# Expert-job row fetch and result save in the MoE loop: moved from the GpSimd DMA queue to the ScalarE queue, with the save handshake reduced to one semaphore

A Trainium2 kernel in raw Bass, reviewed for correctness before it was run.

## The reference

~~~python
import jax, jax.numpy as jnp
from jax import lax
import numpy as np
D_MODEL = 1024
BATCH = 1
SEQ = 256
DEPTH = 2
N_A = DEPTH // 2
N_B = DEPTH - N_A
N_DENSE = (DEPTH + 1) // 2
N_MOE = DEPTH // 2
HEAD_DIM = 128
N_HEADS_A = D_MODEL // HEAD_DIM
N_KV_HEADS_A = 2
GROUP_A = N_HEADS_A // N_KV_HEADS_A
N_IDX_HEADS = 8
IDX_DIM = 64
MAX_TOPK = 256
N_HEADS_B = D_MODEL // HEAD_DIM
ROPE_THETA = 500000.0
ROT_FRAC = 4
Q_BLOCK = 128
NORM_EPS = 1e-6
D_FF = 2816
N_EXPERTS = 8
TOP_K_EXPERTS = 2
A_Q = N_HEADS_A * HEAD_DIM
A_K = N_KV_HEADS_A * HEAD_DIM
A_V = N_KV_HEADS_A * HEAD_DIM
A_QI = N_IDX_HEADS * IDX_DIM
A_KI = IDX_DIM
A_WI = N_IDX_HEADS
A_IN = A_Q + A_K + A_V + A_QI + A_KI + A_WI
A_SPLITS = (A_Q, A_Q + A_K, A_Q + A_K + A_V, A_Q + A_K + A_V + A_QI, A_Q + A_K + A_V + A_QI + A_KI)
KV_B = 2 * N_HEADS_B * HEAD_DIM
kernel_name = "yoco_dsa_stickbreaking_moe_block"
def rms_norm(x, w):
    xf = x.astype(jnp.float32)
    y = xf * lax.rsqrt(jnp.mean(xf * xf, axis=-1, keepdims=True) + NORM_EPS)
    return (y * w.astype(jnp.float32)).astype(x.dtype)
def partial_rope(x, pos):
    d = x.shape[-1]
    r = d // ROT_FRAC
    half = r // 2
    inv = ROPE_THETA ** (-jnp.arange(half, dtype=jnp.float32) * 2.0 / r)
    ang = pos.astype(jnp.float32)[:, None] * inv[None, :]
    shape = (1, pos.shape[0]) + (1,) * (x.ndim - 3) + (half,)
    cos = jnp.cos(ang).reshape(shape).astype(x.dtype)
    sin = jnp.sin(ang).reshape(shape).astype(x.dtype)
    x1, x2, rest = x[..., :half], x[..., half:r], x[..., r:]
    return jnp.concatenate([x1 * cos - x2 * sin, x2 * cos + x1 * sin, rest], axis=-1)
def swiglu(u, w_gate_up, w_down):
    g, up = jnp.split(u @ w_gate_up, 2, axis=-1)
    return (jax.nn.silu(g) * up) @ w_down
def dsa_attention(h, norm_w, w_in, q_norm_w, k_norm_w, w_out):
    B, S, _ = h.shape
    topk = min(MAX_TOPK, S // 4)
    pos = jnp.arange(S)
    u = rms_norm(h, norm_w)
    q, k, v, qi, ki, wi = jnp.split(u @ w_in, A_SPLITS, axis=-1)
    q = q.reshape(B, S, N_KV_HEADS_A, GROUP_A, HEAD_DIM)
    k = k.reshape(B, S, N_KV_HEADS_A, HEAD_DIM)
    v = v.reshape(B, S, N_KV_HEADS_A, HEAD_DIM)
    q = partial_rope(rms_norm(q, q_norm_w), pos)
    k = partial_rope(rms_norm(k, k_norm_w), pos)
    qi = partial_rope(qi.reshape(B, S, N_IDX_HEADS, IDX_DIM), pos)
    ki = partial_rope(ki[:, :, None, :], pos)[:, :, 0, :]
    wi = wi * (N_IDX_HEADS ** -0.5)
    s_idx = jnp.arange(S)
    scale = HEAD_DIM ** -0.5
    gather = jax.vmap(lambda kb, ib: kb[ib])
    def block(i):
        start = i * Q_BLOCK
        t = start + jnp.arange(Q_BLOCK)
        qb = lax.dynamic_slice_in_dim(q, start, Q_BLOCK, axis=1)
        qib = lax.dynamic_slice_in_dim(qi, start, Q_BLOCK, axis=1)
        wib = lax.dynamic_slice_in_dim(wi, start, Q_BLOCK, axis=1)
        causal = s_idx[None, :] <= t[:, None]
        rel = jax.nn.relu(jnp.einsum('bqhd,bsd->bqhs', qib, ki).astype(jnp.float32) * (IDX_DIM ** -0.5))
        score = jnp.einsum('bqhs,bqh->bqs', rel, wib.astype(jnp.float32))
        score = jnp.where(causal[None], score, -jnp.inf)
        _, sel = lax.top_k(score, topk)
        sel_valid = sel <= t[None, :, None]
        k_sel = gather(k, sel)
        v_sel = gather(v, sel)
        logits = jnp.einsum('bqhgd,bqkhd->bqhgk', qb, k_sel).astype(jnp.float32) * scale
        logits = jnp.where(sel_valid[:, :, None, None, :], logits, -jnp.inf)
        p = jax.nn.softmax(logits, axis=-1).astype(v.dtype)
        o = jnp.einsum('bqhgk,bqkhd->bqhgd', p, v_sel)
        return o.reshape(B, Q_BLOCK, A_Q)
    o = lax.map(block, jnp.arange(S // Q_BLOCK))
    o = jnp.transpose(o, (1, 0, 2, 3)).reshape(B, S, A_Q)
    return o @ w_out
def stick_breaking_attention(h, norm_w, w_q, w_out, k_sb, v_sb):
    B, S, _ = h.shape
    u = rms_norm(h, norm_w)
    q = (u @ w_q).reshape(B, S, N_HEADS_B, HEAD_DIM)
    s_idx = jnp.arange(S)
    scale = HEAD_DIM ** -0.5
    def block(i):
        start = i * Q_BLOCK
        t = start + jnp.arange(Q_BLOCK)
        qb = lax.dynamic_slice_in_dim(q, start, Q_BLOCK, axis=1)
        strict = (s_idx[None, :] < t[:, None])[None, None]
        z = jnp.einsum('bqhd,bshd->bhqs', qb, k_sb).astype(jnp.float32) * scale
        log_beta = jax.nn.log_sigmoid(z)
        log_keep = jnp.where(strict, jax.nn.log_sigmoid(-z), 0.0)
        after = lax.cumsum(log_keep, axis=3, reverse=True) - log_keep
        a = jnp.where(strict, jnp.exp(log_beta + after), 0.0)
        o = jnp.einsum('bhqs,bshd->bqhd', a.astype(v_sb.dtype), v_sb)
        return o.reshape(B, Q_BLOCK, N_HEADS_B * HEAD_DIM)
    o = lax.map(block, jnp.arange(S // Q_BLOCK))
    o = jnp.transpose(o, (1, 0, 2, 3)).reshape(B, S, N_HEADS_B * HEAD_DIM)
    return o @ w_out
def moe_ffn(u, router_w, w_gate_up, w_down):
    B, S, D = u.shape
    tok = u.reshape(B * S, D)
    logits = (tok @ router_w).astype(jnp.float32)
    top_vals, top_idx = lax.top_k(logits, TOP_K_EXPERTS)
    gates = jax.nn.softmax(top_vals, axis=-1)
    dense_gates = jnp.sum(jax.nn.one_hot(top_idx, N_EXPERTS, dtype=jnp.float32) * gates[..., None], axis=1)
    y = jnp.zeros_like(tok)
    for e in range(N_EXPERTS):
        y = y + dense_gates[:, e:e + 1].astype(tok.dtype) * swiglu(tok, w_gate_up[e], w_down[e])
    return y.reshape(B, S, D)
def setup_inputs(seed: int = 0) -> dict:
    key = jax.random.key(seed)
    ks = iter(jax.random.split(key, 32))
    def w(shape, fan_in):
        return jax.random.normal(next(ks), shape, jnp.float32) * (fan_in ** -0.5)
    def gain(shape):
        return 1.0 + 0.02 * jax.random.normal(next(ks), shape, jnp.float32)
    return {
        "x": jax.random.normal(next(ks), (BATCH, SEQ, D_MODEL), jnp.float32),
        "a_norm_w": gain((N_A, D_MODEL)),
        "a_w_in": w((N_A, D_MODEL, A_IN), D_MODEL),
        "a_q_norm_w": gain((N_A, HEAD_DIM)),
        "a_k_norm_w": gain((N_A, HEAD_DIM)),
        "a_w_out": w((N_A, A_Q, D_MODEL), A_Q),
        "kv_norm_w": gain((D_MODEL,)),
        "kv_w": w((D_MODEL, KV_B), D_MODEL),
        "b_norm_w": gain((N_B, D_MODEL)),
        "b_w_q": w((N_B, D_MODEL, N_HEADS_B * HEAD_DIM), D_MODEL),
        "b_w_out": w((N_B, N_HEADS_B * HEAD_DIM, D_MODEL), N_HEADS_B * HEAD_DIM),
        "ffn_norm_w": gain((DEPTH, D_MODEL)),
        "dense_w_gate_up": w((N_DENSE, D_MODEL, 2 * D_FF), D_MODEL),
        "dense_w_down": w((N_DENSE, D_FF, D_MODEL), D_FF),
        "moe_router_w": w((N_MOE, D_MODEL, N_EXPERTS), D_MODEL),
        "moe_w_gate_up": w((N_MOE, N_EXPERTS, D_MODEL, 2 * D_FF), D_MODEL),
        "moe_w_down": w((N_MOE, N_EXPERTS, D_FF, D_MODEL), D_FF),
    }
def reference(x, a_norm_w, a_w_in, a_q_norm_w, a_k_norm_w, a_w_out, kv_norm_w, kv_w,
              b_norm_w, b_w_q, b_w_out, ffn_norm_w, dense_w_gate_up, dense_w_down,
              moe_router_w, moe_w_gate_up, moe_w_down):
    B, S, _ = x.shape
    h = x
    k_sb = v_sb = None
    for l in range(DEPTH):
        if l < N_A:
            h = h + dsa_attention(h, a_norm_w[l], a_w_in[l], a_q_norm_w[l], a_k_norm_w[l], a_w_out[l])
        else:
            j = l - N_A
            h = h + stick_breaking_attention(h, b_norm_w[j], b_w_q[j], b_w_out[j], k_sb, v_sb)
        u = rms_norm(h, ffn_norm_w[l])
        if l % 2 == 0:
            h = h + swiglu(u, dense_w_gate_up[l // 2], dense_w_down[l // 2])
        else:
            m = l // 2
            h = h + moe_ffn(u, moe_router_w[m], moe_w_gate_up[m], moe_w_down[m])
        if l == N_A - 1:
            kv = rms_norm(h, kv_norm_w) @ kv_w
            k_sb, v_sb = jnp.split(kv, 2, axis=-1)
            k_sb = k_sb.reshape(B, S, N_HEADS_B, HEAD_DIM)
            v_sb = v_sb.reshape(B, S, N_HEADS_B, HEAD_DIM)
    return h
_drawn_inputs = setup_inputs
def setup_inputs(seed=0):
    import zlib
    import numpy as np
    out = dict(_drawn_inputs(seed))
    spreads = {}
    factors = {'a_q_norm_w': 3.475, 'a_k_norm_w': 3.697, 'kv_norm_w': 2.736, 'b_norm_w': 3.362}
    for name, (base, spread) in spreads.items():
        noise = np.random.default_rng([zlib.crc32(name.encode()), seed]).standard_normal(out[name].shape)
        drawn = base * np.exp(spread * noise) if base else spread * noise
        out[name] = __import__('jax').numpy.asarray(drawn.astype(out[name].dtype))
    for name, factor in factors.items():
        out[name] = (out[name] * factor).astype(out[name].dtype)
    return out
~~~

## The kernel before

This version passed the check below.

Parts that the change does not touch are left out, as marked.

~~~python
import concourse.bass as bass
from concourse import mybir
from concourse.alu_op_type import AluOpType as ALU
from contextlib import ExitStack
P = 128
TOK = 256
NT = TOK // P
DM = 1024
KD = DM // P
HD = 128
NH = 8
NKV = 2
GROUP = NH // NKV
IH, ID = 8, 64
A_IN = 2120
C_K, C_V, C_QI, C_KI, C_WI = 1024, 1280, 1536, 2048, 2112
TOPK = 64
F = 2816
FSTEP = 256
STEPS = F // FSTEP
NEXP = 8
SLOTS = 96
CHUNKS = -(-TOK // SLOTS)
JOBS = NEXP * CHUNKS
RING = 4
EPS = 1e-6
SCALE = HD ** -0.5
NOT_CAUSAL = -1.0e38
TAKEN = -2.0e38
MASKED = -1.0e30
STRICT_BOUND = 2.0 ** 100
NO_SLOT = -1.0e4
K_ID, K_BEFORE, K_UPTO, K_ONES, K_IMASK, K_SLOT, K_COS, K_SIN = 0, 128, 256, 384, 512, 768, 864, 896
K_EPS, K_ROW, K_TOKEN = 928, 929, 945
K_HD_EPS = 947
K_END = 948
NORM_A, NORM_F0, NORM_F1, NORM_KV, NORM_B = range(5)
T_IN, T_OUT, T_DENSE = 0, 5, 7
T_BQ, T_BK, T_BV, T_BO = T_DENSE + STEPS, T_DENSE + STEPS + 2, T_DENSE + STEPS + 4, T_DENSE + STEPS + 6
T_MOE = T_BO + 2
E_COLS = (1024, 1024, 768)
GROUPS = len(E_COLS)
E_UP = 4 * GROUPS
I_COLS, I_HALF = 584, 292
IN_TILES = {2: ((0, 256), (C_K, 256)), 3: ((256, 512),), 4: ((768, 256), (C_V, 256))}
def program(nc, x, a_norm_w, a_w_in, a_q_norm_w, a_k_norm_w, a_w_out, kv_norm_w, kv_w, b_norm_w,
# ... lines 47 to 49 left out
    ACT = mybir.ActivationFunctionType
    AX = mybir.AxisListType
    ctx = ExitStack()
    with ctx:
        def sb(name, shape, dt=f32):
            return ctx.enter_context(nc.sbuf_tensor(name, shape, dt))
        def sem(name):
            return ctx.enter_context(nc.semaphore(name))
        up_ring = sb("up_ring", [P, RING, 4096])
        dn_ring = sb("dn_ring", [P, RING, 2048])
        with nc.sbuf_tensor("up_more0", [P, 4096], f32) as up_more0:
            pass
        up_hi = sb("up_hi", [P, 2, 2048], f32r)
        with nc.sbuf_tensor("up_more1", [P, 4096], f32) as up_more1:
            pass
        up_lo = sb("up_lo", [P, 2, 2048], f32r)
        with nc.sbuf_tensor("dn_more", [P, 2, 2048], f32) as dn_more:
# ... lines 67 to 73 left out
        with nc.sbuf_tensor("e_mem", [P, 4096], f32) as e_mem:
# ... lines 75 to 94 left out
        rt = sb("rt", [P, 10, NT, NEXP])
        slot_of = sb("slot_of", [P, NT, JOBS + 1])
        gate_of = sb("gate_of", [P, NT, JOBS + 1])
        n_last_job = sb("n_last_job", [P, 1], i32)
        rows_f = sb("rows_f", [P, 8, NT, NEXP])
        rows_i = sb("rows_i", [P, 2, NT], i32)
        tick = sb("tick", [1, 1])[:, :]
        rows_x = sb("rows_x", [P, 2, NT], i32)
        x_rows = nc.dram_tensor("x_rows", (JOBS * SLOTS, DM), f32, kind="Internal").ap()
        y_rows = nc.dram_tensor("y_rows", (JOBS * SLOTS, DM), f32, kind="Internal").ap()
# ... lines 105 to 161 left out
        route_T = work[0:NEXP, 0:TOK]
        m_y = q_flat[0:SLOTS, 0:DM]
        m_u = q_flat[:, DM:DM + KD * SLOTS]
        m_u_now = work[:, 768:768 + KD * SLOTS]
        m_hT = e_mem[:, 768:768 + GROUPS * 768].rearrange("p (g c) -> p g c", g=GROUPS)
        y_first = u
        m_x = u[:, 0, 0:768]
        m_xT = e_mem[:, 768 + GROUPS * 768:2 * 768 + GROUPS * 768]
        y_second = up_ring[:, T_MOE % RING, 0:NT * DM].rearrange("p (t c) -> p t c", t=NT)
        pair = [ctx.enter_context(nc.psum_tensor(f"pair{i}", [P, 1024], f32)) for i in range(4)]
# ... lines 172 to 200 left out
        o_ps, o_h, o_l = sem("o_ps"), sem("o_h"), sem("o_l")
        res_ps = sem("res_ps")
        dve_chain = sem("dve_chain")
        silu_done, hid_raw, hid_h, hid_l = sem("silu_done"), sem("hid_raw"), sem("hid_h"), sem("hid_l")
        bk_sb, bq_sb = sem("bk_sb"), sem("bq_sb")
        z_ps, z_abs, z_exp, z_log = sem("z_ps"), sem("z_abs"), sem("z_exp"), sem("z_log")
        sp_done, kept_ps, stick_done, stick_consts = sem("sp_done"), sem("kept_ps"), sem("stick_done"), sem("stick_consts")
        v_ps, v_sb = sem("v_ps"), sem("v_sb")
        hT_ps, hT_act, hT_dve = sem("hT_ps"), sem("hT_act"), sem("hT_dve")
        routeT_ps, routeT_act, routeT_dve, total_ps = sem("routeT_ps"), sem("routeT_act"), sem("routeT_dve"), sem("total_ps")
        route_ps, route_top, route_exp, sel_done = sem("route_ps"), sem("route_top"), sem("route_exp"), sem("sel_done")
        rank_ps, jobs_known = sem("rank_ps"), sem("jobs_known")
        first_gather, first_u_act, first_u_dve = sem("first_gather"), sem("first_u_act"), sem("first_u_dve")
        e_silu, e_raw, e_hT = sem("e_silu"), sem("e_raw"), sem("e_hT")
        e_y_act, e_y_dve = sem("e_y_act"), sem("e_y_dve")
        e_pick, e_pickT, e_pickT_sb = sem("e_pick"), sem("e_pickT"), sem("e_pickT_sb")
        e_up_in = [sem(f"e_up_in{n}") for n in range(2)]
        e_dn_in = [sem(f"e_dn_in{n}") for n in range(2)]
        e_gather, e_u, e_u_now = sem("e_gather"), sem("e_u"), sem("e_u_now")
        e_y_left = sem("e_y_left")
        e_scatter, e_added, out_done = sem("e_scatter"), sem("e_added"), sem("out_done")
        y_out, y_saved, tick_done, tick_last = sem("y_out"), sem("y_saved"), sem("tick_done"), sem("tick_last")
        y_zero, y_cleared = sem("y_zero"), sem("y_cleared")
        y_in_first = [sem(f"y_in_first{t}") for t in range(NT)]
        y_in_second = [sem(f"y_in_second{t}") for t in range(NT)]
        row_step = sem("row_step")
        u_ready, x_cleared, x_out, m_x_in, x_free = (sem(n) for n in ("u_ready", "x_cleared", "x_out", "m_x_in", "x_free"))
        block = ctx.enter_context(nc.Block())
        def up_tile(n, cols=512):
            return up_ring[:, n % RING, 0:KD * cols].rearrange("p (k c) -> p k c", k=KD)
        def index_tile(half):
            return up_ring[:, half, 0:4 * I_COLS].rearrange("p (k c) -> p k c", k=4)
        def expert_slot(i):
            return i % E_UP % E_RING
        def expert_tile(i):
            s = expert_slot(i)
            return up_ring[:, (T_MOE + s) % RING, :] if s < RING else (up_more0, up_more1)[s - RING][:, :]
        def expert_cols(i):
            cols = E_COLS[i % E_UP // 4]
            return expert_tile(i)[:, 0:4 * cols].rearrange("p (k c) -> p k c", k=4)
        def expert_in(i):
            s = expert_slot(i)
            return up_in[(T_MOE + s) % RING] if s < RING else e_up_in[s - RING]
# ... lines 244 to 280 left out
        E_DN_RING = RING + 2
        E_RING = RING + 2
        FIRST = 3
        DN_LATE = 2
        E_DN_LATE = 4
        THIRD = SLOTS // 3
# ... lines 287 to 294 left out
        def raw_piece(n, cols=512):
            tile, part = tile_part(n)
            return up_ring[:, tile % RING, 4 * cols * part:4 * cols * (part + 1)]
        def softmax_part(g):
            i0, n, t, ps = ((0, 4, 0, bank[4]), (0, 4, 1, pair[1]), (4, 2, 0, bank[5]), (4, 2, 1, bank[6]),
# ... lines 300 to 303 left out
        def _(sp):
            for t in range(NT):
                sp.dma_start(h[:, t, :], x[0, P * t:P * t + P, :]).then_inc(x_in[t], 16)
            def columns(n, w, *blocks):
                if n >= RING:
                    sp.wait_ge(*((up_used, 2 * (n - RING + 1)) if n - RING < T_OUT else (up_l, split_end(n - RING))))
                src = w.rearrange("(k p) c -> p k c", p=P)
                cols, at = sum(size for _, size in blocks), 0
                for c0, size in blocks:
                    sp.dma_start(up_tile(n, cols)[:, :, at:at + size], src[:, :, c0:c0 + size]).then_inc(up_in[n % RING], 16)
                    at += size
            for half, k0, k1, arrived in ((0, 0, 2, idx_first), (0, 2, 4, up_in[0]), (1, 0, 4, up_in[1])):
                rows = slice(512 * half + P * k0, 512 * half + P * k1)
                sp.dma_start(index_tile(half)[:, k0:k1, :],
                             a_w_in[0, rows, C_QI:C_QI + I_COLS].rearrange("(k p) c -> p k c", p=P)).then_inc(arrived, 16)
# ... lines 319 to 348 left out
            def expert_up(i, e):
                g, c0 = i // 4, sum(E_COLS[:i // 4])
                for part in range(2):
                    k = 4 * (i % 2) + 2 * part
                    src = eup[bass.ds(e, 1), :, k:k + 2, i % 4 // 2, c0:c0 + E_COLS[g]]
                    sp.dma_start(expert_cols(i)[:, 2 * part:2 * part + 2, :], src.rearrange("e p k c -> (e p) k c"))\
                      .then_inc(expert_in(i), 16)
            def expert_dn(m, e):
                src = edn[bass.ds(e, 1), :, m, :]
                sp.dma_start(expert_dn_tile(m), src.rearrange("e p c -> (e p) c")).then_inc(expert_dn_in(m), 16)
            sp.wait_ge(dn_used, 2 * STEPS)
            expert_dn(0, 0)
# ... lines 361 to 374 left out
            def job(k, e, next_e, first=False, last=False):
                for i in range(E_RING, E_UP + E_RING):
                    if i < E_UP or not last:
                        sp.wait_ge(up_used, tile_done(i - E_RING, k))
                        expert_up(i % E_UP, e if i < E_UP else next_e)
                    m = i - E_DN_LATE
                    if m < STEPS and not (first and m < E_DN_RING):
                        sp.wait_ge(dn_used, job_free(m, k))
                        expert_dn(m, e)
                    if STEPS <= m < STEPS + 2 and not last:
                        sp.wait_ge(dn_used, job_free(m - STEPS, k + 1))
                        expert_dn(m - STEPS, next_e)
            job(0, 0, 1, first=True)
            with sp.Fori(1, NEXP - 1) as k:
                job(k, k, k + 1)
            sp.wait_ge(jobs_known, 1)
            last_job = sp.value_load(n_last_job[0:1, 0:1], min_val=NEXP - 1, max_val=JOBS - 1)
            with sp.If(last_job > NEXP - 1):
                for c in range(1, CHUNKS):
                    job(c * NEXP - 1, NEXP - 1, 0)
                    with sp.Fori(0, NEXP - 1) as e:
                        job(e + c * NEXP, e, e + 1)
            job(last_job, NEXP - 1, None, last=True)
            for half in range(2):
                for t in range(NT):
                    c = slice(512 * half, 512 * half + 512)
                    sp.wait_ge(e_added, NT * half + t + 1)
                    sp.dma_start(out[0, P * t:P * t + P, c], h[:, t, c]).then_inc(out_done, 16)
            sp.wait_ge(out_done, 16 * 2 * NT)
        @block.tensor
        def _(pe):
# ... lines 406 to 423 left out
            def token_columns(n, t, ps, cols=512, o_before=None):
                hi, lo = (buffer(b, n, 4 * cols).rearrange("p (k c) -> p k c", k=4) for b in (up_hi, up_lo))
                for j in range(4):
                    if j % 2 == 0 and o_before is not None:
                        pe.wait_ge(o_l, o_before + j // 2 + 1)
                    k = 4 * tile_part(n)[1] + j
# ... lines 430 to 760 left out
            def gather_first():
                pe.wait_ge(e_pick, 1)
                for k in range(KD):
# ... lines 764 to 767 left out
                    if k % 2 == 1:
                        mm.then_inc(first_gather if k < KD - 1 else e_gather, 1)
            def on_third(out, a, w, place, start, stop):
                return pe.matmul(out, a, w, start=start, stop=stop, tile_position=(0, THIRD * place), skip_group_check=True)
            def part_of(v, place):
                return v[THIRD * place:THIRD * place + THIRD, :]
            def expert_up(k, i):
# ... lines 775 to 801 left out
            def expert_dn(k, i):
# ... lines 803 to 805 left out
                if i == 0:
                    pe.wait_ge(e_y_act, k + 1)
                    pe.wait_ge(e_y_dve, k + 1)
                w = expert_dn_tile(i).rearrange("p (b n) -> p b n", b=2)
                thirds = [[hidden_third(i, f, n) for n in range(3)] for f in range(2)]
# ... lines 811 to 845 left out
            def scatter_last(k):
                pe.wait_ge(e_pickT_sb, 1)
                pe.wait_ge(e_y_left, k + 1)
                for t in range(NT):
                    pe.matmul((pair[2], pair[0])[t][:, 0:512], m_pickT[:, P * t:P * t + P], m_y[:, 0:512], start=True, stop=True)\
                      .then_inc(e_scatter, 1)
                pe.wait_ge(e_y_act, k + 2)
                pe.wait_ge(e_y_dve, k + 2)
                for t in range(NT):
                    pe.matmul((pair[2], pair[0])[t][:, 512:1024], m_pickT[:, P * t:P * t + P], m_y[:, 512:1024], start=True, stop=True)\
# ... lines 856 to 872 left out
        def _(act):
# ... lines 874 to 892 left out
            def squares_half(n, half):
                for t in range(NT):
                    if n == 0:
                        act.wait_ge(x_in[t], 16)
                    else:
                        act.wait_ge(h_done, 4 * (n - 1) + NT * half + t + 1)
                    c = slice(512 * half, 512 * half + 512)
                    act.activation(u[:, t, c], h[:, t, c], ACT.Square, scale=DM ** -0.5,
                                   accum_out=mean_sq[:, n, t, half:half + 1]).then_inc(sumsq, 1)
# ... lines 902 to 917 left out
            def output_part(n, ps):
                act.wait_ge(o_ps, n + 1)
                for part in range(2):
                    c = 4 * (n % 2) + 2 * part
                    copy(uT_hi[:, c:c + 2, :], pair[ps][:, 512 * part:512 * part + 512].rearrange("p (i t) -> p i t", i=2))\
                        .then_inc(o_h, 1)
            act.wait_ge(warm_set, 1)
# ... lines 925 to 954 left out
            def relu_scores(n):
                act.wait_ge(idx_qk, n + 1)
                for odd in range(2):
                    ps = bank[(4, 6, 4)[n] + odd]
                    if n == 0:
                        dst, src = rel0[:, odd:8:2, :], ps.rearrange("p (i s) -> p i s", i=4)
                    else:
                        dst, src = rel1[:, 4 * (n - 1) + odd:4 * n:2, :], ps.rearrange("p (i s) -> p i s", i=2)
                    act.activation(dst, src, ACT.Relu, scale=ID ** -0.5).then_inc(rel_done, 1)
            def heads_T(n, ps):
                act.wait_ge(qk_T, n + 1)
# ... lines 966 to 983 left out
            for half in range(2):
                c = slice(4 * half, 4 * half + 4)
                copy(uT_hi[:, c, :], uT_in[:, c, :]).then_inc(in_h, 1)
            up_piece(4)
# ... lines 988 to 1127 left out
            for b, known in ((0, first_u_act), (2, e_u_now)):
                act.wait_ge(first_gather, b + 1)
                for k in (2 * b, 2 * b + 1):
                    c = slice(SLOTS * k, SLOTS * k + SLOTS)
                    e = copy(m_u_now[:, c], bank[gather_bank[b]][:, SLOTS * (k % 2):SLOTS * (k % 2) + SLOTS],
                             nw[:, KD * NORM_F1 + k:KD * NORM_F1 + k + 1])
                e.then_inc(known, 1)
            act.wait_ge(route_top, 1)
            for t in range(NT):
                e = act.activation(rt[:, 6, t, :], rt[:, 0, t, :], ACT.Exp, bias=rt[:, 9, t, 2:3], scale=rs[:, 3, t:t + 1])
            e.then_inc(route_exp, 1)
            def gathered(k):
                act.wait_ge(e_u, k + 1)
                act.wait_ge(up_used, tile_done(-1, k))
                copy(m_u_now, m_u).then_inc(e_u_now, 1)
            def silu_step(k, g, first=False):
                act.wait_ge(up_used, tile_done(4 * g + 1, k))
                if not first:
                    act.wait_ge(e_hT, group_done(g - 1, k))
                cols = hidden_cols(g)
                act.activation(m_hid[:, 0:3 * cols].rearrange("p (n c) -> p n c", n=3),
                               gate_ps[:, 0:768].rearrange("p (n c) -> p n c", n=3)[:, :, 0:cols], ACT.Silu).then_inc(e_silu, 1)
            def result(k):
                act.wait_ge(dn_used, job_piece(STEPS, STEPS - 1, 1, k))
                act.wait_ge(y_saved, k + 1)
                copy(m_y[:, 0:512], bank[2][0:SLOTS, :]).then_inc(e_y_left, 1)
                copy(m_y[0:32, 768:1024], bank[2][96:128, 0:256])
                copy(m_y[32:64, 768:1024], bank[2][96:128, 256:512]).then_inc(e_y_act, 1)
            def iteration(k, i, last=False):
                if i == E_UP and not last:
                    gathered(k + 1)
                if i % 4 == 1 and (i < E_UP or not last):
                    silu_step(k + i // E_UP, i % E_UP // 4)
                if i == STEPS - 1 + E_DN_LATE:
                    result(k)
                if i == 7 and last:
                    act.wait_ge(e_pickT, 1)
                    copy(m_pickT, bank[5][0:SLOTS, 0:TOK]).then_inc(e_pickT_sb, 1)
            def job(k, last=False):
                act.activation(one_out[:, :], ones[0:1, 0:1], ACT.Silu)
                for i in range(FIRST, E_UP + FIRST):
                    iteration(k, i, last)
            silu_step(0, 0, first=True)
            with act.Fori(0, NEXP - 1) as k:
                job(k)
            act.wait_ge(jobs_known, 1)
            last_job = act.value_load(n_last_job[0:1, 0:1], min_val=NEXP - 1, max_val=JOBS - 1)
            with act.If(last_job > NEXP - 1):
                with act.Fori(NEXP - 1, JOBS - 1) as k:
                    job(k)
            job(last_job, last=True)
        @block.gpsimd
        def _(pool):
            pool.wait_ge(ident_in, 16)
            pool.tensor_copy(ident_r, ident).then_inc(tables_set, 1)
            pool.wait_ge(consts_in, 16)
            pool.wait_ge(qkw_in, 32)
# ... lines 1185 to 1187 left out
            pool.wait_ge(logits_ps, 6)
            pool.memset(m_y, 0.0).then_inc(y_zero, 1)
            pool.wait_ge(y_zero, 1)
            pool.wait_ge(up_used, 2 * (T_DENSE + 3))
            def clear(rows, first, end, done):
                pool.dma_start(rows[first * SLOTS:end * SLOTS, :].rearrange("(j s) c -> s j c", s=SLOTS),
                               m_y.unsqueeze(1).to_broadcast([SLOTS, end - first, DM])).then_inc(done, 16)
            clear(y_rows, NEXP - 1, JOBS, y_cleared)
            clear(x_rows, 1, 12, x_cleared)
            clear(x_rows, 12, JOBS, x_cleared)
            pool.wait_ge(dn_used, 2 * STEPS)
            pool.memset(minus_ones, -1.0)
            pool.tensor_copy(ident_r, ident).then_inc(stick_consts, 1)
            pool.tensor_scalar(not_strict, upto, STRICT_BOUND, None, ALU.mult).then_inc(stick_consts, 1)
            steps = [0]
            def then_next(ins):
                steps[0] += 1
                ins.then_inc(row_step, 1)
                pool.wait_ge(row_step, steps[0])
            def folded(v):
                for n in (4, 2, 1):
                    then_next(pool.tensor_tensor(v[:, :, 0:n], v[:, :, 0:n], v[:, :, n:2 * n], ALU.add))
                return v[:, :, 0:1]
            pool.memset(tick, 0.0).then_inc(y_saved, 1)
            def fetch(j):
                for place in range(4):
                    part = slice(THIRD * place, THIRD * place + THIRD)
                    src = x_rows[bass.ds(j * SLOTS, SLOTS), 256 * place:256 * place + 256]
                    pool.dma_start(m_x[part, :].rearrange("t (n c) -> t n c", n=3),
                                   src.rearrange("(n t) c -> t n c", n=3)).then_inc(m_x_in, 16)
            pool.wait_ge(jobs_known, 1)
            rank, routed, gate, misc = rt[:, 3], rt[:, 5], rt[:, 7], rt[:, 9]
            row, second, first_row, second_row, gate1, gate2, kept, spare = (rows_f[:, j] for j in range(8))
            then_next(pool.tensor_tensor(row, rank, expert_row, ALU.add))
            for c in range(1, CHUNKS):
                then_next(pool.tensor_scalar(spare, rank, SLOTS * c - NO_SLOT, float((NEXP - 1) * SLOTS), ALU.is_ge, ALU.mult))
                then_next(pool.tensor_tensor(row, row, spare, ALU.add))
            then_next(pool.tensor_scalar(second, second, 2.0, None, ALU.is_ge))
            then_next(pool.tensor_tensor(second, second, routed, ALU.mult))
            then_next(pool.tensor_tensor(spare, routed, second, ALU.subtract))
            then_next(pool.tensor_tensor(first_row, row, spare, ALU.mult))
            then_next(pool.tensor_tensor(second_row, row, second, ALU.mult))
            then_next(pool.tensor_tensor(gate1, gate, spare, ALU.mult))
            then_next(pool.tensor_tensor(gate2, gate, second, ALU.mult))
            first_row, second_row = (folded(v) for v in (first_row, second_row))
            then_next(pool.tensor_scalar(rows_x[:, 0, :].unsqueeze(2), first_row, NO_SLOT, None, ALU.add))
            then_next(pool.tensor_scalar(rows_x[:, 1, :].unsqueeze(2), second_row, NO_SLOT, None, ALU.add))
            pool.wait_ge(u_ready, NT)
            pool.wait_ge(x_cleared, 32)
            for which in range(2):
                for t in range(NT):
                    pool.indirect_dma_start(x_rows, bass.IndirectOffsetOnAxis(rows_x[:, which, t:t + 1], 0), u[:, t, :], None)\
                        .then_inc(x_out, 16)
            gate1, gate2 = (folded(v) for v in (gate1, gate2))
            then_next(pool.tensor_scalar(spare[:, 0, 0:1], misc[:, 0, 6:7], float(SLOTS), float((NEXP - 1) * SLOTS) - NO_SLOT,
                                         ALU.mult, ALU.add))
            then_next(pool.tensor_scalar(kept[:, :, 0:1], second_row, spare[:, 0, 0:1], None, ALU.is_lt))
            then_next(pool.tensor_tensor(gate2, gate2, kept[:, :, 0:1], ALU.mult))
            then_next(pool.tensor_tensor(second_row, second_row, first_row, ALU.subtract))
            then_next(pool.tensor_tensor(second_row, second_row, kept[:, :, 0:1], ALU.mult))
            then_next(pool.tensor_tensor(second_row, second_row, first_row, ALU.add))
            then_next(pool.tensor_scalar(rows_i[:, 0, :].unsqueeze(2), first_row, NO_SLOT, None, ALU.add))
            then_next(pool.tensor_scalar(rows_i[:, 1, :].unsqueeze(2), second_row, NO_SLOT, None, ALU.add))
            pool.wait_ge(x_out, 16 * 2 * NT)
            def save(k):
                pool.wait_ge(y_saved, k + 1)
                pool.wait_ge(x_free, k + 1)
                pool.tensor_tensor(tick, tick, tick, ALU.mult).then_inc(tick_done, 1)
                fetch(k + 1)
                pool.wait_ge(e_y_act, k + 2)
                pool.wait_ge(e_y_dve, k + 2)
                pool.dma_start(y_rows[bass.ds(k * SLOTS, SLOTS), :], m_y).then_inc(y_out, 16)
                pool.wait_ge(tick_done, k + 1)
                pool.wait_ge(y_out, 16 * k + 16)
                pool.tensor_tensor(tick, tick, tick, ALU.mult).then_inc(y_saved, 1)
            with pool.Fori(0, NEXP - 1) as k:
                save(k)
            last_job = pool.value_load(n_last_job[0:1, 0:1], min_val=NEXP - 1, max_val=JOBS - 1)
            with pool.If(last_job > NEXP - 1):
                with pool.Fori(NEXP - 1, JOBS - 1) as k:
                    save(k)
            pool.wait_ge(y_saved, last_job + 1)
            pool.wait_ge(x_free, last_job + 1)
            pool.tensor_tensor(tick, tick, tick, ALU.mult).then_inc(tick_last, 1)
            for t in range(NT):
                pool.indirect_dma_start(y_first[:, t, :], None, y_rows, bass.IndirectOffsetOnAxis(rows_i[:, 0, t:t + 1], 0))\
                    .then_inc(y_in_first[t], 16)
            pool.wait_ge(up_used, tile_done(E_RING, last_job))
            pool.wait_ge(tick_last, 1)
            pool.tensor_tensor(tick, tick, tick, ALU.mult)
            for t in range(NT):
                pool.indirect_dma_start(y_second[:, t, :], None, y_rows, bass.IndirectOffsetOnAxis(rows_i[:, 1, t:t + 1], 0))\
                    .then_inc(y_in_second[t], 16)
        @block.vector
        def _(dve):
            marks = [0]
            def mark(ins):
                marks[0] += 1
                ins.then_inc(dve_chain, 1)
                return marks[0]
            def reads(n):
                dve.wait_ge(dve_chain, n)
            def rstd(n, t):
# ... lines 1291 to 1322 left out
            def output_part(n, ps):
                for part in range(2):
                    dve.wait_ge(o_h, 2 * n + part + 1)
                    c = slice(4 * (n % 2) + 2 * part, 4 * (n % 2) + 2 * part + 2)
                    dve.tensor_tensor(uT_lo[:, c, :], pair[ps][:, 512 * part:512 * part + 512].rearrange("p (i t) -> p i t", i=2),
                                      uT_hi[:, c, :].bitcast(f32), ALU.subtract).then_inc(o_l, 1)
            def add_half(tile0, first_bank, res0, half):
                for t in range(NT):
                    if t == 0:
                        dve.wait_ge(res_ps, res0 + half + 1)
                    else:
                        dve.wait_ge(up_used, 2 * tile0 + 3 + half)
                    c = slice(512 * half, 512 * half + 512)
                    dve.tensor_tensor(h[:, t, c], h[:, t, c], bank[first_bank + 2 * half + t], ALU.add).then_inc(h_done, 1)
            def rope(v, half, tables):
# ... lines 1338 to 1368 left out
            for half in range(2):
                c = slice(4 * half, 4 * half + 4)
                dve.wait_ge(in_h, half + 1)
                dve.tensor_tensor(uT_lo[:, c, :], uT_in[:, c, :], uT_hi[:, c, :].bitcast(f32), ALU.subtract).then_inc(in_l, 1)
# ... lines 1373 to 1514 left out
            for half in range(2):
                for t in range(NT):
                    c = slice(512 * half, 512 * half + 512)
                    if (t, half) != (1, 1):
                        dve.wait_ge(down_done, NT * half + t + 1)
# ... lines 1520 to 1570 left out
            def stream_T(half):
                dve.wait_ge(hT_ps, 2 * half + 2)
                dve.tensor_copy(h_T[:, 4 * half:4 * half + 4, P:TOK], bank[5 + 2 * half].rearrange("p (j c) -> p j c", j=4))\
                   .then_inc(hT_dve, 1)
            dve.memset(slot_of[:, :, JOBS:JOBS + 1], NO_SLOT).then_inc(e_y_act, 1)
            dve.memset(gate_of[:, :, 0:1], 0.0).then_inc(e_y_dve, 1)
            stream_T(0)
            add_half(T_BO, 0, 2, 1)
# ... lines 1579 to 1607 left out
            def pick(j):
                for t in range(NT):
                    last = dve.tensor_scalar(m_pick[:, t, :], slot_no, slot_of[:, t, bass.ds(j, 1)], None, ALU.is_equal)
                last.then_inc(e_pick, 1)
            slots = [dve.tensor_scalar(slot_of[:, :, NEXP * c:NEXP * (c + 1)], rank, NO_SLOT - SLOTS * c, None, ALU.add)
# ... lines 1613 to 1618 left out
            def first_slots(b):
                dve.wait_ge(*((first_gather, b + 1) if b < 3 else (e_gather, 1)))
                for k in (2 * b, 2 * b + 1):
                    c = slice(SLOTS * k, SLOTS * k + SLOTS)
                    e = dve.tensor_scalar(m_u_now[:, c], bank[gather_bank[b]][:, SLOTS * (k % 2):SLOTS * (k % 2) + SLOTS],
                                          nw[:, KD * NORM_F1 + k:KD * NORM_F1 + k + 1], None, ALU.mult)
# ... lines 1625 to 1632 left out
            def gathered(k):
                dve.wait_ge(m_x_in, 64 * k)
                dve.transpose(m_xT.rearrange("p (b t) -> p b t", t=THIRD), m_x.rearrange("p (b c) -> p b c", c=THIRD))\
                   .then_inc(x_free, 1)
                dve.wait_ge(x_free, k + 1)
                dve.wait_ge(e_u_now, k)
                w = nw[:, KD * NORM_F1:KD * (NORM_F1 + 1)].unsqueeze(1).unsqueeze(3).to_broadcast([P, 3, KD, THIRD])
                dve.tensor_tensor(m_u.rearrange("p (k n t) -> p n k t", n=3, t=THIRD),
                                  m_xT.rearrange("p (n k t) -> p n k t", n=3, t=THIRD), w, ALU.mult).then_inc(e_u, 1)
            def add_saved(rows_in, rows, which, t):
                dve.wait_ge(rows_in[t], 16)
                reads(mark(dve.scalar_tensor_tensor(h[:, t, :], rows[:, t, :], rows_f[:, which, t, 0:1], h[:, t, :], ALU.mult, ALU.add)))
            def add_scattered(k, half):
                for t in range(NT):
                    c = slice(512 * half, 512 * half + 512)
                    dve.wait_ge(e_scatter, NT * half + t + 1)
                    dve.scalar_tensor_tensor(h[:, t, c], (pair[2], pair[0])[t][:, c], gate_of[:, t, bass.ds(k + 1, 1)], h[:, t, c],
                                             ALU.mult, ALU.add).then_inc(e_added, 1)
            def hidden_step(k, g):
                cols = hidden_cols(g)
                dve.wait_ge(e_silu, group_done(g, k))
                dve.wait_ge(up_used, tile_done(4 * g + 3, k))
                v = m_hid[:, 0:3 * cols].rearrange("p (n c) -> p n c", n=3)
                dve.tensor_tensor(v, v, up_ps[:, 0:768].rearrange("p (n c) -> p n c", n=3)[:, :, 0:cols], ALU.mult).then_inc(e_raw, 1)
                dve.wait_ge(e_raw, group_done(g, k))
                dve.transpose(m_hT[:, g, 0:3 * cols].rearrange("p (m b t) -> p m b t", b=2, t=THIRD),
                              m_hid[:, 0:3 * cols].rearrange("p (m c b) -> p m b c", b=2, c=THIRD)).then_inc(e_hT, 1)
            def result(k):
                dve.wait_ge(dn_used, job_piece(STEPS, STEPS, 0, k))
                dve.wait_ge(y_saved, k + 1)
                dve.tensor_copy(m_y[:, 512:768], bank[3][0:SLOTS, 0:256])
                dve.tensor_copy(m_y[64:96, 768:1024], bank[3][96:128, 0:256]).then_inc(e_y_dve, 1)
            def iteration(k, i, last=False):
                if i % 4 == 3 and i < E_UP:
                    hidden_step(k, i // 4)
                if i == STEPS - 1 + E_DN_LATE:
                    result(k)
                if i == 3 and last:
                    dve.wait_ge(e_gather, 1)
                    pick(k)
                if i == 9 and not last:
                    gathered(k + 1)
                if last and i in (7, 8):
                    add_saved(y_in_first, y_first, 4, i - 7)
                if last and i in (9, 10):
                    add_saved(y_in_second, y_second, 5, i - 9)
            def job(k, last=False):
                for i in range(FIRST, E_UP + FIRST):
                    iteration(k, i, last)
            def late_routing():
                for t in range(NT):
                    dve.tensor_scalar(u[:, t, :].rearrange("p (q k c) -> p k q c", q=4, c=THIRD),
                                      h[:, t, :].rearrange("p (k q c) -> p k q c", q=4, c=THIRD),
                                      rs[:, 3, t:t + 1], None, ALU.mult).then_inc(u_ready, 1)
                dve.wait_ge(first_u_dve, 2)
                reads(mark(dve.tensor_scalar(misc[:, 0, 6:7], misc[:, 0, 5:6], float(SLOTS), float(JOBS - NEXP),
                                             ALU.is_gt, ALU.mult)))
                for t in range(NT):
                    last = dve.tensor_tensor_scan(rows_f[:, 1, t, :], ones[:, 0:NEXP], routed[:, t, :], 0.0, ALU.mult, ALU.add)
                last.then_inc(x_free, 1)
                dve.tensor_scalar(n_last_job[:, :], misc[:, 0, 6:7], float(NEXP - 1), None, ALU.add).then_inc(e_u, 1)
                dve.wait_ge(route_exp, 1)
# ... lines 1695 to 1701 left out
            late_routing()
            with dve.Fori(0, NEXP - 1) as k:
                job(k)
            dve.wait_ge(jobs_known, 1)
            last_job = dve.value_load(n_last_job[0:1, 0:1], min_val=NEXP - 1, max_val=JOBS - 1)
            with dve.If(last_job > NEXP - 1):
                with dve.Fori(NEXP - 1, JOBS - 1) as k:
                    job(k)
            job(last_job, last=True)
            add_scattered(last_job, 0)
            add_scattered(last_job, 1)
def shape_constants():
    import numpy as np
    c = np.zeros((P, K_END), np.float32)
    r = np.arange(P)
# ... lines 1717 to 1725 left out
    c[:, K_ROW:K_ROW + NT * NEXP] = SLOTS * np.tile(np.arange(NEXP), NT)
# ... lines 1727 to 1731 left out
_INS = ["x", "a_norm_w", "a_w_in", "a_q_norm_w", "a_k_norm_w", "a_w_out", "kv_norm_w", "kv_w", "b_norm_w",
        "b_w_q", "b_w_out", "ffn_norm_w", "dense_w_gate_up", "dense_w_down", "moe_router_w",
        "moe_w_gate_up", "moe_w_down"]
def kernel(**inputs):
    import numpy as np
    import concourse.bacc as bacc
    from concourse.bass_utils import run_bass_kernel_spmd
    nc = bacc.Bacc("TRN2", target_bir_lowering=False, num_devices=1)
    arrays = {f"in_{name}": np.ascontiguousarray(inputs[name]) for name in _INS}
    arrays["in_consts"] = shape_constants()
    args = [nc.dram_tensor(name, a.shape, mybir.dt.from_np(a.dtype), kind="ExternalInput").ap()
            for name, a in arrays.items()]
    args.append(nc.dram_tensor("out_0", (1, TOK, DM), mybir.dt.float32, kind="ExternalOutput").ap())
# ... lines 1745 to 1747 left out
~~~

## The change

Each MoE job has to fetch the next job's token rows from `x_rows` into `m_x` and store its finished rows from `m_y` to `y_rows`. The change issues both transfers from the ScalarE instruction stream, so hardware generates their descriptors and GpSimd no longer runs a per-job loop. The relay through `y_saved` and `tick_done` goes away. ScalarE and VectorE now wait directly on `y_out`, which a GpSimd memset seeds with 16 so that job 0 may write `m_y` without a previous save.

~~~diff
--- before.py
+++ after.py
@@ -218,9 +218,9 @@
         e_dn_in = [sem(f"e_dn_in{n}") for n in range(2)]
         e_gather, e_u, e_u_now = sem("e_gather"), sem("e_u"), sem("e_u_now")
         e_y_left = sem("e_y_left")
         e_scatter, e_added, out_done = sem("e_scatter"), sem("e_added"), sem("out_done")
-        y_out, y_saved, tick_done, tick_last = sem("y_out"), sem("y_saved"), sem("tick_done"), sem("tick_last")
+        y_out, tick_last = sem("y_out"), sem("tick_last")
         y_zero, y_cleared = sem("y_zero"), sem("y_cleared")
         y_in_first = [sem(f"y_in_first{t}") for t in range(NT)]
         y_in_second = [sem(f"y_in_second{t}") for t in range(NT)]
         row_step = sem("row_step")
@@ -1148,19 +1148,35 @@
                 act.activation(m_hid[:, 0:3 * cols].rearrange("p (n c) -> p n c", n=3),
                                gate_ps[:, 0:768].rearrange("p (n c) -> p n c", n=3)[:, :, 0:cols], ACT.Silu).then_inc(e_silu, 1)
             def result(k):
                 act.wait_ge(dn_used, job_piece(STEPS, STEPS - 1, 1, k))
-                act.wait_ge(y_saved, k + 1)
+                act.wait_ge(y_out, 16 * k + 16)
                 copy(m_y[:, 0:512], bank[2][0:SLOTS, :]).then_inc(e_y_left, 1)
                 copy(m_y[0:32, 768:1024], bank[2][96:128, 0:256])
                 copy(m_y[32:64, 768:1024], bank[2][96:128, 256:512]).then_inc(e_y_act, 1)
+            def fetch(j):
+                act.wait_ge(x_out, 16 * 2 * NT)
+                act.wait_ge(x_free, j)
+                for place in range(4):
+                    part = slice(THIRD * place, THIRD * place + THIRD)
+                    src = x_rows[bass.ds(j * SLOTS, SLOTS), 256 * place:256 * place + 256]
+                    act.dma_start(m_x[part, :].rearrange("t (n c) -> t n c", n=3),
+                                  src.rearrange("(n t) c -> t n c", n=3)).then_inc(m_x_in, 16)
+            def save(k):
+                act.wait_ge(e_y_act, k + 2)
+                act.wait_ge(e_y_dve, k + 2)
+                act.dma_start(y_rows[bass.ds(k * SLOTS, SLOTS), :], m_y).then_inc(y_out, 16)
             def iteration(k, i, last=False):
+                if i == FIRST and not last:
+                    fetch(k + 1)
                 if i == E_UP and not last:
                     gathered(k + 1)
                 if i % 4 == 1 and (i < E_UP or not last):
                     silu_step(k + i // E_UP, i % E_UP // 4)
                 if i == STEPS - 1 + E_DN_LATE:
                     result(k)
+                    if not last:
+                        save(k)
                 if i == 7 and last:
                     act.wait_ge(e_pickT, 1)
                     copy(m_pickT, bank[5][0:SLOTS, 0:TOK]).then_inc(e_pickT_sb, 1)
             def job(k, last=False):
@@ -1207,15 +1223,9 @@
             def folded(v):
                 for n in (4, 2, 1):
                     then_next(pool.tensor_tensor(v[:, :, 0:n], v[:, :, 0:n], v[:, :, n:2 * n], ALU.add))
                 return v[:, :, 0:1]
-            pool.memset(tick, 0.0).then_inc(y_saved, 1)
-            def fetch(j):
-                for place in range(4):
-                    part = slice(THIRD * place, THIRD * place + THIRD)
-                    src = x_rows[bass.ds(j * SLOTS, SLOTS), 256 * place:256 * place + 256]
-                    pool.dma_start(m_x[part, :].rearrange("t (n c) -> t n c", n=3),
-                                   src.rearrange("(n t) c -> t n c", n=3)).then_inc(m_x_in, 16)
+            pool.memset(tick, 0.0).then_inc(y_out, 16)
             pool.wait_ge(jobs_known, 1)
             rank, routed, gate, misc = rt[:, 3], rt[:, 5], rt[:, 7], rt[:, 9]
             row, second, first_row, second_row, gate1, gate2, kept, spare = (rows_f[:, j] for j in range(8))
             then_next(pool.tensor_tensor(row, rank, expert_row, ALU.add))
@@ -1247,27 +1257,10 @@
             then_next(pool.tensor_tensor(second_row, second_row, kept[:, :, 0:1], ALU.mult))
             then_next(pool.tensor_tensor(second_row, second_row, first_row, ALU.add))
             then_next(pool.tensor_scalar(rows_i[:, 0, :].unsqueeze(2), first_row, NO_SLOT, None, ALU.add))
             then_next(pool.tensor_scalar(rows_i[:, 1, :].unsqueeze(2), second_row, NO_SLOT, None, ALU.add))
-            pool.wait_ge(x_out, 16 * 2 * NT)
-            def save(k):
-                pool.wait_ge(y_saved, k + 1)
-                pool.wait_ge(x_free, k + 1)
-                pool.tensor_tensor(tick, tick, tick, ALU.mult).then_inc(tick_done, 1)
-                fetch(k + 1)
-                pool.wait_ge(e_y_act, k + 2)
-                pool.wait_ge(e_y_dve, k + 2)
-                pool.dma_start(y_rows[bass.ds(k * SLOTS, SLOTS), :], m_y).then_inc(y_out, 16)
-                pool.wait_ge(tick_done, k + 1)
-                pool.wait_ge(y_out, 16 * k + 16)
-                pool.tensor_tensor(tick, tick, tick, ALU.mult).then_inc(y_saved, 1)
-            with pool.Fori(0, NEXP - 1) as k:
-                save(k)
             last_job = pool.value_load(n_last_job[0:1, 0:1], min_val=NEXP - 1, max_val=JOBS - 1)
-            with pool.If(last_job > NEXP - 1):
-                with pool.Fori(NEXP - 1, JOBS - 1) as k:
-                    save(k)
-            pool.wait_ge(y_saved, last_job + 1)
+            pool.wait_ge(y_out, 16 * last_job + 16)
             pool.wait_ge(x_free, last_job + 1)
             pool.tensor_tensor(tick, tick, tick, ALU.mult).then_inc(tick_last, 1)
             for t in range(NT):
                 pool.indirect_dma_start(y_first[:, t, :], None, y_rows, bass.IndirectOffsetOnAxis(rows_i[:, 0, t:t + 1], 0))\
@@ -1658,9 +1651,9 @@
                 dve.transpose(m_hT[:, g, 0:3 * cols].rearrange("p (m b t) -> p m b t", b=2, t=THIRD),
                               m_hid[:, 0:3 * cols].rearrange("p (m c b) -> p m b c", b=2, c=THIRD)).then_inc(e_hT, 1)
             def result(k):
                 dve.wait_ge(dn_used, job_piece(STEPS, STEPS, 0, k))
-                dve.wait_ge(y_saved, k + 1)
+                dve.wait_ge(y_out, 16 * k + 16)
                 dve.tensor_copy(m_y[:, 512:768], bank[3][0:SLOTS, 0:256])
                 dve.tensor_copy(m_y[64:96, 768:1024], bank[3][96:128, 0:256]).then_inc(e_y_dve, 1)
             def iteration(k, i, last=False):
                 if i % 4 == 3 and i < E_UP:
~~~

## The check

The check is the build for the chip, then a run in the instruction-level simulator with its race detector on. The run must end, and the outputs must be finite and agree with the reference within bounds. The ways it can end:

A. it passes
B. a data race: two accesses to the same memory (SBUF, PSUM or DRAM) that nothing orders, a PSUM bank conflict among them
C. a semaphore race: a wait that different increments can meet, or an increment or clear that is not ordered with a wait and can change what the wait sees
D. deadlock or hang: instructions wait on each other for ever, whether the build finds the cycle, the simulator stops, or the run times out
E. NaN or inf turns up in an output or on the way
F. wrong values: finite, but they differ from the reference by more than the check allows
G. a read of memory that was never written or still holds another tile's data, or an access out of bounds
H. the build refuses the kernel: no space, an operand or instruction that the hardware rules do not allow, or a check of the builder such as low-precision accumulation
I. the chip stops the program with an error

## The review, before the run

Constants: `E_UP` = 12, `FIRST` = 3, `CHUNKS` = 3 and `JOBS` = 24. `last_job` is 7 or 23. Each job runs i = 3..14, with `fetch(k + 1)` at 3 and `result(k)` plus `save(k)` at 14.

**`y_out` counts.** The memset gives 16 and each save adds 16. `result(k)` on both engines waits for 16k+16, which is the seed plus saves 0..k-1. `job(last_job, last=True)` issues no save, so the final total is 16·last_job+16. That is exactly what the last `result` and GpSimd's `pool.wait_ge(y_out, 16 * last_job + 16)` ask for (128 or 384).

**`y_out` ordering.** `save(0)` follows ScalarE's own wait for 16, so the seed cannot be confused with a DMA increment. `save(k)` also waits `e_y_dve >= k + 2`, so VectorE has passed its wait before the next increment is issued. At most one save is in flight, so partial increments from HWDGE engines cannot fill another transfer's count.

**`m_y`.** `e_y_act` and `e_y_dve` each start at 1 from VectorE memsets, so k+2 means `result(k)` has finished. ScalarE waits on its own `e_y_act` before the DMA, which covers its copies. Rewriting for k+1 waits for the save's full completion. The early clear DMAs also read `m_y`. GpSimd waits `x_cleared` before the scatters, and ScalarE waits `x_out` before `result(0)`. VectorE gets the same order through `m_x_in`. The wait on `y_cleared` is not shown, but nothing around it changes.

**`m_x` and `u`.** `fetch(j)` overwrites `u[:, 0, 0:768]`. `act.wait_ge(x_out, 16 * 2 * NT)` covers all four scatters that read `u` and write `x_rows`. `act.wait_ge(x_free, j)` counts one seed plus transposes 1..j-1, so the previous `m_x` has been read. Four DMAs of 16 give 64 per job, matching `m_x_in, 64 * k`. The next fetch cannot start before VectorE has consumed the previous 64.

**Deadlock, job 0.** ScalarE blocks at i = 3 until `x_out` reaches 64. That needs VectorE's `late_routing` and GpSimd's row arithmetic. The only visible ScalarE input is `route_exp`, issued before `silu_step(0, 0, first=True)`. VectorE runs `late_routing` before its job loop, so no cycle is visible.

**Deadlock, later jobs.** `save(k)` blocks ScalarE until VectorE's `result(k)`. ScalarE has already done `gathered(k + 1)` at 12 and `silu_step(k + 1, 0)` at 13. The PE therefore has what it needs to finish the down projection and the next job's first tiles. The next silu, at i = 5, belongs to later PE work. `fetch(k + 2)` needs the transpose from i = 9 of job k, which has passed.

**Final gather.** GpSimd's `y_out` wait covers all saved rows and orders the `tick` memset before its read. The `x_free` wait frees `m_x` before `y_first`, which is also `u`, is written. `x_out` reaches GpSimd transitively through ScalarE's saves. `value_load` still follows `jobs_known`.

**Shapes and issue rules.** The access patterns are unchanged: 32 partitions × 3 × 256 for the fetch and 96 × 1024 for the save. Neither casts nor accumulates, so by the Trainium skill's "DMA: Bandwidth & Descriptors" they may go through HWDGE. SP already uses loop-register DRAM offsets in its DMAs. The largest row bound is 23·96+96 = 2304 = `JOBS * SLOTS`.

**Numerics.** Data, layouts and arithmetic are the same.

**Least trust:** `pool.memset(tick, 0.0).then_inc(y_out, 16)`, a compute instruction adding 16 to a semaphore that DMAs also increment. The same skill page advises a dedicated DMA semaphore that is 0 at first use. The counts are nevertheless unambiguous, because the seed is consumed before any DMA. What remains is a possible refusal by the builder or detector. The hidden PE order is the second unknown.

A 75%, B 5%, C 6%, D 6%, E 1%, F 1%, G 1%, H 4%, I 1%.

Forecast: A.

## The result

The version passed the check. It also gave the right result on a Trainium2 chip.

## Which parts matter

Each of these was run through the same check:

- the change without its part at lines 222 to 222 (from `y_out, y_saved, tick_done, tick_last = sem("y_out"), sem("y_saved"), s`) of the kernel before: passed the check

## Why

The version passed the check and gave the right result on a Trainium2 chip. One run with a part left out is shown. It kept the old declarations of `y_saved` and `tick_done`, and it passed too, so removing those names carries no weight. No other part was run alone, so the rest is argued from the code.

**The `y_out` count.** It is seeded with 16 by `pool.memset(tick, 0.0).then_inc(y_out, 16)`, and each save adds 16. `result(k)` on ScalarE and VectorE waits for `16 * k + 16`, which is the seed plus saves 0 to k-1.
- `save(k)` waits for `e_y_act` and `e_y_dve` at `k + 2`, so both engines have passed their own `y_out` wait before save k can add anything. No partial DMA count can stand in for an earlier save.
- The last job saves nothing. The final total is therefore 16·`last_job` + 16, which is exactly GpSimd's last wait: 128 for `last_job` 7 and 384 for 23.
- Without the seed, `result(0)` would wait for 16. Only `save(0)` could add it, and `save(0)` comes after `result(0)` in ScalarE's code, so the kernel would hang (not run).

**`m_y`, written by two engines and read by the save.** ScalarE waits on its own `e_y_act` before `act.dma_start(y_rows[...], m_y)`. That wait matters because a DMA issue does not by itself wait for ScalarE's copies to complete. Leaving it out could let the save read rows still being written (not run).

**`m_x`, which is `u[:, 0, 0:768]`.** The first fetch overwrites bytes that the scatters into `x_rows` read, and it reads the rows that they write. The order comes from `act.wait_ge(x_out, 16 * 2 * NT)`, four scatters of 16. Nothing else printed before ScalarE's trip 0 gives this order, so dropping the line would leave a race there (not run). Later fetches are ordered twice. `act.wait_ge(x_free, j)` counts the seed and the earlier transposes. ScalarE's `gathered` has also already waited for `e_u`, which follows the transpose.

**No cycle.** In job k, ScalarE issues `fetch(k + 1)` at i = 3, `gathered(k + 1)` at 12, `silu_step(k + 1, 0)` at 13, then `result(k)` and `save(k)` at 14. VectorE's `gathered(k + 1)` is at 9 and its `result(k)` at 14. When ScalarE stops in `save(k)` for VectorE's `result(k)`, everything visible that VectorE needs from ScalarE has already been issued. Had the fetch been placed after `gathered(k + 1)`, ScalarE would wait for `e_u` while VectorE waited for `m_x_in`, and both would stop (not run).

**End of the kernel.** GpSimd's direct wait on `x_out` is gone, but its `y_out` wait implies it, since each save follows ScalarE's wait on `x_out`. The same wait includes the seed, so the `tick` memset is finished before `tick` is read. `pool.wait_ge(x_free, last_job + 1)` frees `m_x` before `y_first` is written over it.

**Not settled.** Nothing shown says whether the check's inputs took the branch `last_job > NEXP - 1`. If they did not, saves 7 to 22 did not run. Those saves write rows that `clear(y_rows, NEXP - 1, JOBS, y_cleared)` also writes, and the wait on `y_cleared` is in none of the printed lines. That clear also reads `m_y`, which ScalarE's `result(0)` overwrites on every path. The race check reported nothing there, which points to an order that reaches ScalarE before any save, but the line that gives it is not shown.

## On a chip

The chip run gave the right result, so what stays open is other data and other timing: nothing shown says that either run took the path with `last_job` 23. The Trainium skill's "DMA: Bandwidth & Descriptors" advises a DMA semaphore that is dedicated and 0 at first use, while `y_out` is seeded by a memset; the code consumes that seed before the first save, and the one chip run agrees.

## The review in hindsight

The forecast was right. What decided it was the `y_out` argument: the review counted seed and saves to the final total, then noted that `save(k)` also waits for `e_y_dve`, so the next increment cannot start before VectorE has passed its wait. The job-0 wait on `x_out` and the order of fetch, gather, silu and save were also traced to lines. Its least-trusted place, the memset adding 16 to a semaphore that DMAs use, was accepted by the builder, the simulator and the chip.

One step was stated without its reason: "The wait on `y_cleared` is not shown, but nothing around it changes." The issuing engine does change. The saves that write `y_rows` used to be issued by GpSimd, the engine that issued the clear, and are now issued by ScalarE. For the saves of jobs 7 and up, the order against the clear has to come from a wait that reaches ScalarE. The GpSimd code from the clears to the end is printed and holds no wait on `y_cleared`, so GpSimd did not supply that order by such a wait in the earlier version either. In both versions a save follows `e_y_act` and `e_y_dve`, and `result(0)`, which overwrites the `m_y` that the clear reads, has to come after the clear. The claim therefore holds as far as the printed code goes, but the review should have given this chain.

## What to carry to other kernels

When a DMA moves to another engine's queue, list every wait that the old engine held before it and find the line that gives the new engine the same order, directly or through a chain. When a relay semaphore is replaced by the DMA's own, count seed and increments to the exact final total, and check that the next DMA cannot be issued before the issuing engine has waited for the count so far or every waiter for that count has passed its wait. The issuing engine needs a completion wait or an explicit drain on its own writes too, because dispatching an instruction is not finishing it, as the Trainium skill's "PSUM — Partial Sum Buffer" states. Place the new blocking waits in code order against what the other engines need from that engine.
